# A change to a kernel

A Trainium2 kernel in raw Bass. Each change is traced through the code before it is run; then its result is given, and at the end why.

## The inputs

From the reference program:

~~~python
D_MODEL = 1024
BATCH = 1
SEQ = 512
DEPTH = 2
CHUNK = 64
N_MIXERS = 2
FOX_HEADS = 16
FOX_HEAD_DIM = D_MODEL // FOX_HEADS
FOX_Q_BLOCK = 128
FOX_IN = 3 * D_MODEL + FOX_HEADS
GLA_HEADS = 4
GLA_KEY_DIM = D_MODEL // 2
GLA_VAL_DIM = D_MODEL
GLA_DK = GLA_KEY_DIM // GLA_HEADS
GLA_DV = GLA_VAL_DIM // GLA_HEADS
GLA_GATE_RANK = 16
GLA_GATE_TAU = 16.0
GLA_IN = 2 * GLA_KEY_DIM + GLA_VAL_DIM + GLA_GATE_RANK + GLA_VAL_DIM
D_FF = 4 * D_MODEL
EPS = 1e-6
N_FOX_LAYERS = (DEPTH + 1) // 2
N_GLA_LAYERS = DEPTH // 2
kernel_name = 'fox_gla_hybrid_trunk'
_drawn_inputs = setup_inputs
def setup_inputs(seed: int = 0) -> dict:
    key = jax.random.key(seed)
    ks = jax.random.split(key, 14)
    D = D_MODEL
    nrm = jax.random.normal
    x = nrm(ks[0], (BATCH, SEQ, D), jnp.float32)
    fox_w_in = nrm(ks[1], (N_FOX_LAYERS, D, FOX_IN), jnp.float32) * D ** -0.5
    fox_b_f = jax.random.uniform(ks[2], (N_FOX_LAYERS, FOX_HEADS), jnp.float32, 0.0, 3.0)
    fox_w_out = nrm(ks[3], (N_FOX_LAYERS, D, D), jnp.float32) * D ** -0.5
    gla_w_in = nrm(ks[4], (N_GLA_LAYERS, D, GLA_IN), jnp.float32) * D ** -0.5
    gla_w_gate_up = nrm(ks[5], (N_GLA_LAYERS, GLA_GATE_RANK, GLA_KEY_DIM), jnp.float32) * GLA_GATE_RANK ** -0.5
    gla_b_gate = 0.1 * nrm(ks[6], (N_GLA_LAYERS, GLA_KEY_DIM), jnp.float32)
    gla_norm_g = 1.0 + 0.05 * nrm(ks[7], (N_GLA_LAYERS, GLA_DV), jnp.float32)
    gla_w_out = nrm(ks[8], (N_GLA_LAYERS, GLA_VAL_DIM, D), jnp.float32) * GLA_VAL_DIM ** -0.5
    mlp_w_up = nrm(ks[9], (DEPTH, D, D_FF), jnp.float32) * D ** -0.5
    mlp_w_down = nrm(ks[10], (DEPTH, D_FF, D), jnp.float32) * D_FF ** -0.5
    norm_mix_g = 1.0 + 0.05 * nrm(ks[11], (DEPTH, D), jnp.float32)
    norm_mlp_g = 1.0 + 0.05 * nrm(ks[12], (DEPTH, D), jnp.float32)
    norm_final_g = 1.0 + 0.05 * nrm(ks[13], (D,), jnp.float32)
    return {'x': x, 'fox_w_in': fox_w_in, 'fox_b_f': fox_b_f, 'fox_w_out': fox_w_out,
            'gla_w_in': gla_w_in, 'gla_w_gate_up': gla_w_gate_up, 'gla_b_gate': gla_b_gate,
            'gla_norm_g': gla_norm_g, 'gla_w_out': gla_w_out,
            'mlp_w_up': mlp_w_up, 'mlp_w_down': mlp_w_down,
            'norm_mix_g': norm_mix_g, 'norm_mlp_g': norm_mlp_g, 'norm_final_g': norm_final_g}
def setup_inputs(seed=0):
    import zlib
    import numpy as np
    out = dict(_drawn_inputs(seed))
    spreads = {}
    factors = {'gla_b_gate': 2.983, 'gla_norm_g': 3.142}
    for name, (base, spread) in spreads.items():
        noise = np.random.default_rng([zlib.crc32(name.encode()), seed]).standard_normal(out[name].shape)
        drawn = base * np.exp(spread * noise) if base else spread * noise
        out[name] = __import__('jax').numpy.asarray(drawn.astype(out[name].dtype))
    for name, factor in factors.items():
        out[name] = (out[name] * factor).astype(out[name].dtype)
    return out
~~~

## The kernel

This version passes the check below. Parts that the changes do not touch are left out, as marked.

~~~python
from contextlib import ExitStack
import concourse.bass as bass
from concourse import mybir
F32 = mybir.dt.float32
F32R = mybir.dt.float32r
BF16 = mybir.dt.bfloat16
I32 = mybir.dt.int32
U8 = mybir.dt.uint8
ALU = mybir.AluOpType
ACT = mybir.ActivationFunctionType
AX_X = mybir.AxisListType.X
ds = bass.ds
P = 128
S = 512
TB = S // P
# ... lines 16 to 22 stand in the diff
PAIRS = FOX_H // 2
GLA_H = 4
GLA_K = D // 2
DK = GLA_K // GLA_H
DV = D // GLA_H
RANK = 16
# ... lines 29 to 46 left out
V_U = ((0, 1), (3, 4))
QK_U = (2, 5, 6, 7, 8, 9, 10, 11)
# ... lines 49 to 51 left out
GROUPS = DFF // D
WINO_UNITS = 11
U0, U1, U2, U3, W11, T1, T2, W22, T3, W21, T4 = range(WINO_UNITS)
HI_SLOT = (0, 1, 3, 1, 2, 0, 1, 2, 0, 1, 2)
STAGE = (0, 1, 2, 0, 3, 3, 3, 0, 1, 2, 3)
# ... lines 57 to 61 left out
PRODUCTS = ((W11, A_11, 4), (T1, A_R1, 6), (T2, A_S2, 4), (W22, A_S4, 6), (T3, A_S3, 4), (W21, A_12, 2), (T4, A_22, 4))
SUMS = ((0, 0, 1), (2, 1, 1), (0, 1, -1), (0, 1, 1), (2, 1, -1), (0, 0, 1), (2, 0, 1))
HB = 2 * P
GLA_U = MLP0_U + GROUPS * WINO_UNITS
GLA_OUT_U = GLA_U + 3 * GLA_H
MLP1_U = GLA_OUT_U + 4
UNITS = MLP1_U + GROUPS * WINO_UNITS
GQK_U = (GLA_U, GLA_U + 4, GLA_U + 6, GLA_U + 9)
GV_U = ((GLA_U + 1, GLA_U + 2), (GLA_U + 7, GLA_U + 8))
GR_U = (GLA_U + 3, GLA_U + 5, GLA_U + 10, GLA_U + 11)
# ... lines 72 to 74 left out
LEFT_BY = {4: 1, 5: 2, 6: 5, 7: 6, 8: 5, 9: 7, 10: 8, 11: 9, 12: 10, 13: 11, 14: 12, 15: 4,
           GLA_U + 5: GLA_U + 3, GLA_U + 11: GLA_U + 9}
HALVES_OF = {1: ((7, 0),), 2: ((7, 1),), 3: ((8, 0),), 4: ((8, 1),), 5: ((9, 0),), 6: ((9, 1),), 7: ((10, 0),),
             8: ((10, 1),), 9: ((11, 0),), 10: ((11, 1),), 11: ((12, 0), (12, 1)), 12: ((13, 0), (13, 1)),
             14: ((14, 0), (14, 1))}
LOADS_AFTER = {0: (6, 8), 2: (7,), 4: (9,), 6: (10,), 8: (11,), 10: (12,), 12: (13,), 14: (14,)}
MOVES = 7
HALVED = (0, 7, 8, 9, 10, 11, 12, 13, 14)
def qk_bank(head):
    return 1 if head == 2 else 0
def goT_bank(k):
    return 2 + k if k in (2, 3) else 6 + k % 2 if k < OUT_EARLY else k % 2
def turn_banks(head):
    return (5, 6, 7) if head < FOX_H - 1 else (2, 3, 4)
def slot_of(c):
    if c < MLP0_U:
        return FOX_SLOT[c]
    return (c - GLA_U) % SLOTS
def loads_of(c):
    return 4 if c in QK_U else 2 if c in GQK_U else 1
def plain(c):
    return c < MLP0_U or GLA_U <= c < MLP1_U
def loaded(c, slot):
    earlier = sum(loads_of(u) for u in range(c + 1) if plain(u) and slot_of(u) == slot)
    return earlier + (c >= GLA_U) * GROUPS * LOADS_PER_SLOT[slot]
def wino_loaded(layer, unit):
    loads = [(u, slot) for u, slot, _ in WINO_LOADS]
    slot = dict(loads)[unit]
    of_slot = [u for u, at in loads if at == slot]
    return loaded((MLP0_U, MLP1_U)[layer] - 1, slot) + of_slot.index(unit) + 1, LOADS_PER_SLOT[slot], slot
# ... lines 105 to 117 left out
        self.eng, self.sem, self.n, self.turns = eng, sem, 0, 0
    def enter(self, turn, per):
        self.turns, self.per, self.at = turn * per, per, self.n
# ... lines 121 to 127 left out
def fox_gla_trunk(nc, x, fox_w_in, fox_b_f, fox_w_out, gla_w_in, gla_w_gate_up, gla_b_gate,
# ... lines 129 to 139 left out
    with ExitStack() as ctx:
        def sb(name, shape, dt=F32, at=ctx):
            return at.enter_context(nc.sbuf_tensor(name, shape, dt))
        def sem(name):
            return ctx.enter_context(nc.semaphore(name))
# ... lines 145 to 152 left out
        through = sb("through", [P, TB])
# ... lines 154 to 169 left out
        with ExitStack() as mem:
# ... lines 171 to 173 left out
            gain_rows = sb("gain_rows", [4 * KT, P], at=mem)
        with ExitStack() as mem:
# ... lines 176 to 185 left out
            qk_scale = sb("qk_scale", [P, 1], at=mem)
            bf_col = sb("bf_col", [FOX_H, 1], at=mem)
            least = sb("least", [P, TB], at=mem)
            rsum = sb("rsum", [P, TB], at=mem)
            rinv = sb("rinv", [P, TB], at=mem)
        with ExitStack() as mem:
            u_raw = sb("u_raw", [P, 2, 8 * HB], at=mem)
            u_hi3 = sb("u_hi3", [P, 3, 7 * HB], F32R, mem)
            u_lo3 = sb("u_lo3", [P, 3, 7 * HB], F32R, mem)
            ge = sb("ge", [P, P], at=mem)
        with ExitStack() as mem:
            o_all = sb("o_all", [P, TB, D], at=mem)
            gq = sb("gq", [P, S], at=mem)
            gk = sb("gk", [P, S], at=mem)
            gv = sb("gv", [P, TB, 2 * DV], at=mem)
            gb = sb("gb", [P, GLA_H, S], at=mem)
            decay = sb("decay", [P, 2, S], at=mem)
            ql = sb("ql", [P, 2, S], at=mem)
# ... lines 204 to 211 stand in the diff
            since = sb("since", [P, TB, P], at=mem)
            tailT = sb("tailT", [P, TB - 1, P], at=mem)
            state = sb("state", [P, TB - 1, DV], at=mem)
        bank = [ctx.enter_context(nc.psum_tensor(f"bank{i}", [P, S], F32)) for i in range(8)]
# ... lines 216 to 218 left out
        gup_loaded, gn_loaded, fgain_loaded = sem("gup_loaded"), sem("gn_loaded"), sem("fgain_loaded")
# ... lines 220 to 226 left out
        gla_filled, xor_filled, xor_made, xor_cut, masks_made = (
            sem("gla_filled"), sem("xor_filled"), sem("xor_made"), sem("xor_cut"), sem("masks_made"))
# ... lines 229 to 243 left out
        scores_done, least_made, exp_made, rinv_made = (
            sem("scores_done"), sem("least_made"), sem("exp_made"), sem("rinv_made"))
# ... lines 246 to 252 stand in the diff
            sem("gq_done"), sem("gk_done"), sem("gq_copied"), sem("gk_copied"))
        gate_done, g_abs, g_min, g_ln, gb_made = (
            sem("gate_done"), sem("g_abs"), sem("g_min"), sem("g_ln"), sem("gb_made"))
        gv_done, gv_copied, r_done, tanh_made, silu_made = (
            sem("gv_done"), sem("gv_copied"), sem("r_done"), sem("tanh_made"), sem("silu_made"))
# ... lines 258 to 267 left out
        def fp(ap):
            return ap.bitcast(F32)
# ... lines 270 to 273 left out
        def v_part(half, j, lo):
            part = vo_by_head[:, 1 + 4 * half:5 + 4 * half, j, :, :]
            return part[:, :, 1:3, :] if lo else part[:, :, 0:4:3, :]
        def o_part(head, lo):
            first = head % 2 * FOX_HD
            return vo[first:first + FOX_HD, head // 2, lo * S:(lo + 1) * S]
# ... lines 280 to 282 left out
        def u_parts(lo, j, first, last):
            three, slot = ((u_hi3, w_hi), (u_lo3, w_lo))[lo]
            return three[:, j, first * HB:last * HB] if j < 3 else slot[:, 3, first * HB:last * HB]
# ... lines 286 to 291 stand in the diff
            return ap.rearrange("p (c n) -> p c n", c=TB)
        def halves(ap, half):
            two = ap.rearrange("p (n two s) -> p n two s", two=2, s=half)
            return two[:, :, 0, :], two[:, :, 1, :]
        def cols(buf, slot, c, first=0):
# ... lines 297 to 304 left out
        def _(sp):
            def load(i, per, c, dst, src):
# ... lines 307 to 309 left out
                else:
                    late = 1 if c in (GLA_U, GLA_U + 2) else 0
                    sp.wait_ge(w_lo_made, c - SLOTS + 1 + late)
                sp.dma_start(dst, src).then_inc(w_loaded[slot_of(c)], 16)
            def rows_of(src, row, first, slot):
                return (w_stage[:, slot, :].rearrange("p (k n) -> p k n", k=KT // 2),
                        src[:, ds(row, KT // 2), first:first + S])
            def load_rows(i, per, c, src, row):
                for j in range(4):
                    load(i, per, c + j, *rows_of(src, row + (j % 2) * (KT // 2), (j // 2) * S, slot_of(c + j)))
            def load_fox(c):
# ... lines 321 to 325 left out
                elif c in QK_U:
                    pair = QK_U.index(c)
# ... lines 328 to 335 left out
                else:
                    half = 0 if c in V_U[0] else 1
                    kg = V_U[half].index(c)
                    load(0, 0, c, *rows_of(fox_in_d, kg * (KT // 2), 2 * D + half * S, slot_of(c)))
            def move_qk(h):
# ... lines 341 to 345 left out
                sp.dma_start(fp(qa[0:FOX_HD, par, :]), fp(qk_hi[q, :])).then_inc(qk_moved, 16)
                sp.dma_start(fp(qa[FOX_HD:P, par, :]), fp(qk_hi[q, :])).then_inc(qk_moved, 16)
                sp.dma_start(fp(ka[0:FOX_HD, par, :]), fp(qk_hi[k, :])).then_inc(qk_moved, 16)
                sp.dma_start(fp(kb[0:FOX_HD, par, :]), fp(qk_hi[k, :])).then_inc(qk_moved, 16)
                if h == 0:
                    sp.wait_ge(c_made, 2)
                sp.dma_start(fp(kb[FOX_HD:FOX_HD + 2, par, :]), fp(c2[h:h + 33:32, :])).then_inc(qk_moved, 16)
                sp.wait_ge(qk_lo_made, h + 1)
                sp.dma_start(fp(ka[FOX_HD:P, par, :]), fp(qk_lo[k, :])).then_inc(qk_moved, 16)
                sp.dma_start(fp(qb[0:FOX_HD, par, :]), fp(qk_lo[q, :])).then_inc(qk_moved, 16)
# ... lines 356 to 377 left out
            for c in range(GLA_U, GLA_OUT_U):
                if c in GQK_U:
                    a, to = GQK_U.index(c), cols(w_stage, slot_of(c), 2 * DK)
                    load(0, 0, c, to[:, :, 0:DK], gla_in_d[:, :, a * DK:(a + 1) * DK])
                    sp.dma_start(to[:, :, DK:2 * DK], gla_in_d[:, :, GLA_K + a * DK:GLA_K + (a + 1) * DK]).then_inc(
# ... lines 383 to 386 left out
                else:
                    pair = 0 if c in GV_U[0] else 1
# ... lines 389 to 399 left out
        def _(pool):
# ... lines 401 to 409 left out
            def mlp_norm(layer, n):
# ... lines 411 to 414 left out
                pool.tensor_tensor(mlp_minus[:], mlp_scale[:], minus_one[:], ALU.mult).then_inc(mlp_scale_made, 1)
            def gla_norm():
# ... lines 417 to 420 left out
                pool.tensor_tensor(only[:], ident[:].unsqueeze(1).to_broadcast([P, TB, P]),
                                   rstd[:].unsqueeze(2).to_broadcast([P, TB, P]), ALU.mult).then_inc(only_made, 1)
                pool.tensor_tensor(half_rstd, rstd[:], one_half[:], ALU.mult).then_inc(grstd_made, 1)
# ... lines 424 to 444 left out
            pool.memset(fp(qb[FOX_HD:FOX_HD + 2, :, :]), 1.0).then_inc(fox_consts_made, 1)
            mlp_norm(0, 1)
            pool.wait_ge(gate_lo_made, 1)
            pool.iota(xor, pattern=[[0, P]], base=0, channel_multiplier=1).then_inc(xor_filled, 1)
            pool.iota(other, pattern=[[1, P]], base=0, channel_multiplier=0).then_inc(xor_filled, 1)
# ... lines 450 to 458 stand in the diff
            pool.memset(ql[:], 0.0).then_inc(levels_zeroed, 1)
            pool.memset(kl[:], 0.0).then_inc(levels_zeroed, 1)
            for a in range(GLA_H):
                pool.wait_ge(tail_exp, a + 1)
                pool.wait_ge(gk_copied, a + 1)
                pool.tensor_tensor(tail[:], tail[:], by_block(gk[:])[:, 0:TB - 1, :], ALU.mult).then_inc(ktail_made, 1)
                pool.wait_ge(through_made, a + 1)
                pool.wait_ge(gq_copied, a + 1)
                pool.tensor_tensor(flat(since[:]), flat(since[:]), gq[:], ALU.mult).then_inc(qsince_made, 1)
                for j in range(2):
# ... lines 469 to 471 left out
                    pool.tensor_tensor(orstd[:, two], orstd[:, two], half_rstd[:, two], ALU.mult).then_inc(orstd_made, 1)
# ... lines 473 to 475 left out
        def _(act):
# ... lines 477 to 484 left out
            def split_hi(i, per, c):
                slot = slot_of(c)
                act.wait_ge(w_loaded[slot], loaded(c, slot) * 16)
                if c in LEFT_BY:
                    act.wait_ge(w_begun, LEFT_BY[c] + 1)
                elif c >= MLP0_U:
                    late = 1 if c in (GLA_U, GLA_U + 1, GLA_U + 2) else 0
                    act.wait_ge(w_begun, c - SLOTS + 2 + late)
                if c == FOX_OUT_U + 3:
                    act.wait_ge(o_done, FOX_H)
                act.activation(w_hi[:, slot, :], w_stage[:, slot, :], ACT.Copy).then_inc(w_hi_made, 1)
            def wino_hi(layer, g, unit):
                c = (MLP0_U, MLP1_U)[layer]
                act.wait_ge(w_begun, g * WINO_UNITS + (c + LEFT_FOR[unit] + 1))
                if unit in (T1, T2, T3, T4):
                    act.wait_ge(t_made, g * 4 + (layer * 4 * GROUPS + (T1, T3, T2, T4).index(unit) + 1))
# ... lines 501 to 503 left out
                act.activation(w_hi[:, HI_SLOT[unit], :], w_stage[:, STAGE[unit], :], ACT.Copy).then_inc(w_hi_made, 1)
            def first_up_hi(layer):
# ... lines 506 to 508 left out
                act.activation(w_hi[:, 0, :], w_stage[:, 0, :], ACT.Copy).then_inc(w_hi_made, 1)
            def split_hi_half(c, half):
# ... lines 511 to 516 left out
                act.activation(w_hi[:, slot, part], w_stage[:, slot, part],
                               ACT.Copy).then_inc(w_hi_made if half else w_hi_half, 1)
# ... lines 519 to 528 left out
            def last_norm():
                def right(t):
                    act.wait_ge(right_scaled, t + 1)
                    act.wait_ge(rstd_made, TB + t + 1)
                    act.activation(hn[:, t, S:D], hn[:, t, S:D], ACT.Copy, scale=rstd[:, t:t + 1]).then_inc(y_right, 1)
# ... lines 534 to 563 left out
            def mlp(layer, c):
# ... lines 565 to 573 left out
                def hi(g, j, first, last, of_sums):
# ... lines 575 to 578 left out
                    act.activation(u_parts(0, j, first, last), raw_parts(j, first, last), ACT.Copy).then_inc(u_hi_made, 1)
# ... lines 580 to 606 left out
                with act.Fori(0, GROUPS - 1) as g:
# ... lines 608 to 611 left out
                    act.activation(w_hi[:, HI_SLOT[U0], :], w_stage[:, STAGE[U0], :], ACT.Copy).then_inc(w_hi_made, 1)
# ... lines 613 to 618 left out
                else:
                    act.wait_ge(fgain_loaded, 16)
                    act.activation(fgain, fgain, ACT.Copy, scale=ROOT_D).then_inc(fgain_scaled, 1)
# ... lines 622 to 627 left out
            act.activation(gain[:].rearrange("p n k -> p (n k)"), bank[7][:, 0:4 * KT], ACT.Copy).then_inc(gain_made, 1)
# ... lines 629 to 636 left out
            act.dma_start(gate_w[:, 1, :, :],
                          gla_in_d[:, :, 2 * GLA_K + D:2 * GLA_K + D + RANK]).then_inc(gate_w_loaded, 16)
            split_hi(0, 0, 1)
            act.wait_ge(gate_w_loaded, 32)
            act.activation(gate_hi, gate_w[:], ACT.Copy).then_inc(gate_hi_made, 1)
            split_hi(0, 0, 2)
            def keep_v(half):
                for j, b in enumerate(V_BANKS[half]):
                    act.wait_ge(v_done, half * TB + j + 1)
                    act.activation(v_part(half, j, 0), bank[b][:].rearrange("p (i a d) -> p i a d", i=4, a=2),
                                   ACT.Copy).then_inc(v_hi_made, 1)
            def keep_qk(h):
# ... lines 649 to 653 left out
                act.activation(qk_hi[:], bank[qk_bank(h)][:], ACT.Copy, scale=qk_scale[:, 0:1]).then_inc(qk_hi_made, 1)
# ... lines 655 to 660 left out
            def normalise(h):
                act.wait_ge(rinv_made, h + 1)
                for t in (1, 0):
                    part = probs[:, OFF[t]:OFF[t] + (t + 1) * P]
                    act.activation(part, part, ACT.Copy, scale=rinv[:, t:t + 1]).then_inc(probs_act, 1)
            def keep_pT(h):
                for m, w in enumerate(WIDTH):
# ... lines 668 to 670 left out
                    act.activation(pT_hi[:, m * 512:m * 512 + w], bank[turn_banks(h)[m]][:, 0:w],
                                   ACT.Copy).then_inc(pT_hi_made, 1)
            def keep_o(h):
                act.wait_ge(o_done, h + 1)
                rows = slice(h % 2 * FOX_HD, (h % 2 + 1) * FOX_HD)
                act.activation(o_part(h, 0), bank[1][rows, :], ACT.Copy).then_inc(o_hi_made, 1)
            split_hi(0, 0, 3)
            keep_v(0)
            split_hi(0, 0, 4)
# ... lines 680 to 686 left out
            split_hi(0, 0, 5)
# ... lines 688 to 692 left out
            split_hi(0, 0, 6)
# ... lines 694 to 702 left out
                if head + 3 < FOX_H:
                    keep_qk(head + 3)
            out_slots(0, FOX_OUT_U)
# ... lines 706 to 718 stand in the diff
            for some in (slice(0, 1), slice(1, GLA_H)):
                act.wait_ge(g_abs, GLA_H)
                mine.then(act.activation(glog[:, some, :], glog[:, some, :], ACT.Exp, scale=-1.0))
                act.activation(glog[:, some, :], glog[:, some, :], ACT.Ln, bias=1.0).then_inc(g_ln, 1)
            def keep_v(pair, t):
                act.wait_ge(gv_done, pair * TB + t + 1)
                act.wait_ge(grstd_made, 1)
                if pair:
                    act.wait_ge(go_done, 4)
                act.activation(gv[:, t, :], bank[4 + (t if pair == 0 else t % 2)][:], ACT.Copy,
                               scale=rstd[:, t:t + 1]).then_inc(gv_copied, 1)
            def decays(a, lv):
                act.wait_ge(diff_made, a * LEVELS + lv)
                act.activation(decay[:, lv % 2, :], decay[:, lv % 2, :], ACT.Exp, scale=1.0 / TAU).then_inc(decay_made, 1)
            def tanhs(a, ts=range(TB)):
                act.wait_ge(grstd_made, 1)
# ... lines 735 to 740 left out
            def turn_tail(a):
                act.wait_ge(tail_turned, a + 1)
                act.activation(flat(tailT[:]), bank[2][:, 0:(TB - 1) * P], ACT.Copy).then_inc(tailT_made, 1)
            def keep_goT(k):
# ... lines 745 to 747 left out
                act.activation(hT_hi[:, k, :], bank[goT_bank(k)][:], ACT.Copy,
# ... lines 749 to 843 left out
        def _(pe):
# ... lines 845 to 886 left out
            def unit(i, per, c, shape=None, first=0):
# ... lines 888 to 953 left out
            def mlp(layer, c, adds):
# ... lines 955 to 959 left out
                def product(g, n):
                    unit, part, to = PRODUCTS[n]
                    split_of(g, WINO_UNITS, c + unit)
                    hi, lo = (b[:, HI_SLOT[unit], :].rearrange("p (k n) -> p k n", k=KT // 2) for b in (w_hi, w_lo))
# ... lines 964 to 1027 left out
            def project_qk(h, ks):
# ... lines 1029 to 1040 left out
                hi, lo = (w[:, slot_of(c), :].rearrange("p (k a n) -> p k a n", k=KT, a=2) for w in (w_hi, w_lo))
# ... lines 1042 to 1090 left out
            def out_early(t, ks):
                kg = ks[0] // 4
# ... lines 1093 to 1110 left out
            for head in range(FOX_H):
# ... lines 1112 to 1129 left out
                elif head == 14:
# ... lines 1131 to 1135 left out
            add_rows(0, 0, FOX_OUT_U, (o_hi, o_lo), lambda kg: pe.wait_ge(o_lo_made, 8 * kg + 8), True,
# ... lines 1137 to 1140 left out
            def project_gqk(a, part, ks, before=None):
                first = QK_BANK[0] if a == 0 else QK_BANK[1]
                w = [x[:, :, part * DK:(part + 1) * DK] for x in unit(0, 0, GQK_U[a], 2 * DK)]
                if (before or ks[0] == 0) and part == 0:
                    split_of(0, 0, GQK_U[a])
                    if a == 1:
                        pe.wait_ge(gv_copied, TB)
                    elif a:
                        pe.wait_ge(gk_copied, a)
                to = bank[first + part][:]
                for k in ks:
                    if before:
                        before(k)
                    mm = pe.matmul(to, w[0][:, k, :], hT_lo[:, k, :], start=(k == (ks[0] if before else 0)), stop=False)
                    if k == (ks[0] if before else 0) and part == 0:
                        mm.then_inc(w_begun, 1)
                    pe.matmul(to, w[0][:, k, :], hT_hi[:, k, :], start=False, stop=False)
                    mm = pe.matmul(to, w[1][:, k, :], hT_hi[:, k, :], start=False, stop=(k == (ks[-1] if before else KT - 1)))
                if before or ks[-1] == KT - 1:
                    mm.then_inc((gq_done, gk_done)[part], 1)
            def project_gv(pair, t, kg):
                c, b = GV_U[pair][kg], 4 + (t if pair == 0 else t % 2)
                if t == 0:
                    split_of(0, 0, c)
                if kg == 0:
                    if pair == 0:
                        pe.wait_ge(g_abs, t + 1)
                        pe.wait_ge(g_min, t + 1)
                    elif t < 2:
                        pe.wait_ge(silu_made, 2 * 2)
                    else:
                        pe.wait_ge(gv_copied, TB + t - 1)
                mm = block_of_tokens(bank[b][:], t, unit(0, 0, c), hT, range(4 * kg, 4 * kg + 4), kg == 0, kg == 1, t == 0)
                if kg:
                    mm.then_inc(gv_done, 1)
            def project_gr(a, t):
                if t == 0:
                    split_of(0, 0, GR_U[a])
                    pe.wait_ge(gv_copied, 2 if a < 2 else 2 * TB)
                    if a:
                        pe.wait_ge(silu_made, a * 2)
                mm = block_of_tokens(bank[4 + t // 2][:, (t % 2) * DV:(t % 2 + 1) * DV], t, unit(0, 0, GR_U[a], DV), hT,
                                     range(KT), True, True, t == 0)
                if t % 2:
                    mm.then_inc(r_done, 1)
            def level(a, lv):
# ... lines 1187 to 1189 left out
                else:
                    pe.wait_ge(gk_copied, a + 1)
                    pe.wait_ge(gq_copied, a + 1)
                    qs, ks = gq, gk
# ... lines 1194 to 1206 left out
            def outer(a):
                pe.wait_ge(tailT_made, a + 1)
                pe.wait_ge(gv_copied, TB if a < 2 else 2 * TB)
                for c in range(TB - 1):
                    mm = pe.matmul(bank[2 + c // 2][:, (c % 2) * DV:(c % 2 + 1) * DV], tailT[:, c, :],
                                   gv[:, c, a % 2 * DV:(a % 2 + 1) * DV], start=True, stop=True)
                mm.then_inc(kv_done, 1)
            def attend(a):
# ... lines 1215 to 1221 left out
                for c in range(TB):
                    mm = pe.matmul(to[c], attnT[:, c, :], gv[:, c, a % 2 * DV:(a % 2 + 1) * DV], start=False, stop=True,
# ... lines 1224 to 1226 left out
            def turn_go(k):
                if k < OUT_EARLY:
# ... lines 1229 to 1231 left out
                    elif k < 4:
# ... lines 1233 to 1241 left out
            def out_early(kg, t):
                ks = (range(4), range(4, OUT_EARLY))[kg]
                split_of(0, 0, GLA_OUT_U + kg)
                pe.wait_ge(goT_lo_made, ks[-1] + 1)
                if kg == 0 and t < 2:
                    pe.wait_ge(silu_made, 2 * GLA_H)
                elif kg == 0:
                    pe.wait_ge(goT_lo_made, OUT_EARLY)
                block_of_tokens(bank[4 + t][:], t, unit(0, 0, GLA_OUT_U + kg), hT, ks, kg == 0, False,
                                kg == 0 and t == 0)
# ... lines 1252 to 1266 stand in the diff
                project_gv(0, t, 0)
                project_gv(0, t, 1)
            level(0, 0)
# ... lines 1270 to 1284 left out
            project_gqk(1, 0, lo)
            level(0, 6)
            project_gqk(1, 0, hi)
            project_gqk(1, 1, lo)
            level(0, 7)
            project_gqk(1, 1, hi)
# ... lines 1291 to 1368 left out
            add_rows(0, 0, GLA_OUT_U, hT, lambda kg: pe.wait_ge(goT_lo_made, 4 * kg + 4), False,
# ... lines 1370 to 1373 left out
        def _(dve):
            mine = Steps(dve, dve_step)
            def split_lo(i, per, c):
                slot = slot_of(c)
                dve.wait_ge(w_hi_made, i * per + (c + 1))
                dve.tensor_tensor(w_lo[:, slot, :], w_stage[:, slot, :], fp(w_hi[:, slot, :]),
                                  ALU.subtract).then_inc(w_lo_made, 1)
            def wino_lo(layer, g, unit):
                c = (MLP0_U, MLP1_U)[layer]
                dve.wait_ge(w_hi_made, g * WINO_UNITS + (c + unit + 1))
                unit %= WINO_UNITS
                to, at = HI_SLOT[unit], STAGE[unit]
                dve.tensor_tensor(w_lo[:, to, :], w_stage[:, at, :], fp(w_hi[:, to, :]), ALU.subtract).then_inc(w_lo_made, 1)
# ... lines 1387 to 1398 left out
            def split_lo_half(c, half):
# ... lines 1400 to 1405 left out
                dve.tensor_tensor(w_lo[:, slot, part], w_stage[:, slot, part], fp(w_hi[:, slot, part]),
                                  ALU.subtract).then_inc(w_lo_made if half else w_lo_half, 1)
            def first_norm(t):
                dve.wait_ge(rstd_made, t + 1)
                dve.tensor_scalar(hn[:, t, :], h[:, t, :], rstd[:, t:t + 1], ROOT_D, ALU.mult,
                                  ALU.mult).then_inc(hn_made, 1)
            def scale_right(t):
                dve.wait_ge(fgain_scaled, 1)
                dve.wait_ge(squared, 7 * TB + t + 1)
                dve.tensor_tensor(hn[:, t, S:D], h[:, t, S:D], fgain[:, S:D], ALU.mult).then_inc(right_scaled, 1)
            def left(t):
                dve.wait_ge(rstd_made, TB + t + 1)
                dve.scalar_tensor_tensor(out=hn[:, t, 0:S], in0=h[:, t, 0:S], scalar=rstd[:, t:t + 1],
                                         in1=fgain[:, 0:S], op0=ALU.mult, op1=ALU.mult).then_inc(y_left, 1)
            def norm_lo(n):
                if n == 0:
                    dve.wait_ge(gain_made, 1)
                for k in range(KT):
# ... lines 1424 to 1426 left out
                    dve.scalar_tensor_tensor(out=hT_lo[:, k, :], in0=bank[k][:], scalar=gain[:, GAIN[n], k:k + 1],
                                             in1=fp(hT_hi[:, k, :]), op0=ALU.mult,
                                             op1=ALU.subtract).then_inc(hT_lo_made, 1)
            def late_lo(n, places):
                for i in places:
                    k = ORDER[n][i]
                    dve.wait_ge(hT_hi_made, n * KT + i + 1)
                    dve.scalar_tensor_tensor(out=hT_lo[:, k, :], in0=bank[turn_bank(n, k)][:],
                                             scalar=gain[:, GAIN[n], k:k + 1], in1=fp(hT_hi[:, k, :]),
                                             op0=ALU.mult, op1=ALU.subtract).then_inc(hT_lo_made, 1)
# ... lines 1437 to 1451 left out
            def mlp(layer, c, adds):
# ... lines 1453 to 1460 left out
                def lo(g, j, first, last, part):
                    dve.wait_ge(u_hi_made, g * U_PARTS + (parts + part))
                    dve.tensor_tensor(u_parts(1, j, first, last), raw_parts(j, first, last),
                                      fp(u_parts(0, j, first, last)), ALU.subtract).then_inc(u_lo_made, 1)
                def collect(g, n, ts=range(2)):
# ... lines 1466 to 1468 left out
                    for t in ts:
# ... lines 1470 to 1472 left out
                        dve.scalar_tensor_tensor(out=to, in0=bank[PRODUCTS[n][2] + t][:], scalar=scale, in1=to,
                                                 op0=ALU.mult, op1=ALU.add).then_inc(added, 1)
# ... lines 1475 to 1530 left out
            def make_masks():
# ... lines 1532 to 1534 left out
                for lv in range(1, LEVELS + 1):
                    half = P >> lv
                    mine.then(dve.tensor_scalar(ge[:], xor, float(half), None, ALU.is_ge))
                    dve.scalar_tensor_tensor(out=masks[:, lv - 1, :], in0=xor, scalar=float(2 * half), in1=ge[:],
                                             op0=ALU.is_lt, op1=ALU.mult).then_inc(masks_made, 1)
# ... lines 1540 to 1545 left out
            dve.tensor_tensor(gate_lo, gate_w[:], fp(gate_hi), ALU.subtract).then_inc(gate_lo_made, 1)
            split_lo(0, 0, 2)
            def keep_v(half):
                for j, b in enumerate(V_BANKS[half]):
                    dve.wait_ge(v_hi_made, half * TB + j + 1)
                    dve.tensor_tensor(v_part(half, j, 1), bank[b][:].rearrange("p (i a d) -> p i a d", i=4, a=2),
                                      fp(v_part(half, j, 0)), ALU.subtract).then_inc(v_lo_made, 1)
            def keep_qk(h):
                dve.wait_ge(qk_hi_made, h + 1)
                dve.scalar_tensor_tensor(out=qk_lo[:], in0=bank[qk_bank(h)][:], scalar=qk_scale[:, 0:1], in1=fp(qk_hi[:]),
                                         op0=ALU.mult, op1=ALU.subtract).then_inc(qk_lo_made, 1)
# ... lines 1557 to 1561 left out
            def normalise(h):
# ... lines 1563 to 1565 left out
                for t in (3, 2):
                    part = probs[:, OFF[t]:OFF[t] + (t + 1) * P]
                    dve.tensor_scalar(part, part, rinv[:, t:t + 1], None, ALU.mult).then_inc(probs_dve, 1)
            def keep_pT(h):
                for m, w in enumerate(WIDTH):
                    dve.wait_ge(pT_hi_made, h * 3 + m + 1)
                    dve.tensor_tensor(pT_lo[:, m * 512:m * 512 + w], bank[turn_banks(h)[m]][:, 0:w],
                                      fp(pT_hi[:, m * 512:m * 512 + w]), ALU.subtract).then_inc(pT_lo_made, 1)
            def keep_o(h):
# ... lines 1575 to 1577 left out
                dve.tensor_tensor(o_part(h, 1), bank[1][other, :], fp(o_part(h, 1)), ALU.add).then_inc(o_lo_made, 1)
# ... lines 1579 to 1583 left out
            dve.tensor_tensor(fg[:, 1, :], bank[4][LO_ROW:GATE_ROWS, :], fg[:, 0, :], ALU.add).then_inc(f_summed, 1)
# ... lines 1585 to 1587 left out
            mine.then(dve.tensor_tensor(fg[:, 1, :], fg[:, 1, :], fg[:, 0, :], ALU.subtract))
            mine.then(dve.memset(fg[:, 0, :], 1.0))
            mine.then(dve.tensor_tensor_scan(fg[:, 1, :], fg[:, 0, :], fg[:, 1, :], 0.0, ALU.mult, ALU.add))
            dve.tensor_copy(c2[0:FOX_H, :], fg[:, 1, :]).then_inc(c_made, 1)
            dve.wait_ge(c_made, 1)
            dve.tensor_tensor(c2[32:32 + FOX_H, :], fg[:, 1, :], fp(c2[0:FOX_H, :]), ALU.subtract).then_inc(c_made, 1)
# ... lines 1594 to 1610 left out
                    keep_qk(head + 3)
            add_slots(FOX_OUT_U, FOX_ADDS, 1, 0)
            late_lo(1, range(KT // 2, KT))
# ... lines 1614 to 1624 stand in the diff
                if a:
                    dve.wait_ge(level_kept, (a - 1) * (LEVELS + 1) + 1)
                    dve.wait_ge(ktail_made, a)
                    dve.wait_ge(qsince_made, a)
                    dve.wait_ge(ql_made, a * 2 * LEVELS)
                dve.scalar_tensor_tensor(out=by_block(gq[:]), in0=by_block(bank[first][:]), scalar=DK ** -0.5,
                                         in1=rstd_wide, op0=ALU.mult, op1=ALU.mult).then_inc(gq_copied, 1)
                dve.wait_ge(gk_done, a + 1)
                dve.tensor_tensor(by_block(gk[:]), by_block(bank[first + 1][:]), rstd_wide, ALU.mult).then_inc(gk_copied, 1)
            def gates(a):
                dve.wait_ge(g_min, a + 1)
                dve.wait_ge(g_ln, min(a, 1) + 1)
                mine.then(dve.tensor_tensor(gb[:, a, :], gb[:, a, :], glog[:, a, :], ALU.subtract))
                dve.wait_ge(gla_filled, 4)
                dve.tensor_tensor_scan(gb[:, a, :], flat(restart[:]), gb[:, a, :], 0.0, ALU.mult, ALU.add).then_inc(gb_made, 1)
            def differences(a, lv):
# ... lines 1641 to 1647 left out
                dve.tensor_tensor(to_left, middle, left, ALU.subtract).then_inc(half_diff, 1)
                dve.tensor_tensor(to_right, right, middle, ALU.subtract).then_inc(diff_made, 1)
            def decayed(a, lv):
# ... lines 1651 to 1653 left out
                dve.tensor_tensor(halves(ql[:, lv % 2, :], half)[1], halves(gq[:], half)[1], dr,
                                  ALU.mult).then_inc(ql_made, 1)
                dve.tensor_tensor(halves(kl[:, lv % 2, :], half)[0], halves(gk[:], half)[0], dl,
                                  ALU.mult).then_inc(ql_made, 1)
            def keep(a, lv):
                dve.wait_ge(level_done, a * (LEVELS + 1) + (lv + 1))
                got = by_block(bank[LEVEL_BANK[lv % 2]][:])
                if lv == 0:
                    dve.tensor_tensor(attnT, got, ident[:].unsqueeze(1).to_broadcast([P, TB, P]),
                                      ALU.mult).then_inc(level_kept, 1)
# ... lines 1664 to 1668 left out
            def tail_differences(a):
                b3 = by_block(gb[:, a, :])[:, 0:TB - 1, :]
                dve.tensor_tensor(tail[:], b3[:, :, P - 1:P].to_broadcast([P, TB - 1, P]), b3,
                                  ALU.subtract).then_inc(tail_diff, 1)
# ... lines 1673 to 1675 left out
            def silus(a):
                for j in range(2):
                    dve.wait_ge(tanh_made, a * TB + 2 * j + 2)
                    to = silu_of(a)[:, 2 * j:2 * j + 2, :]
                    dve.scalar_tensor_tensor(out=to, in0=to, scalar=1.0,
                                             in1=bank[4 + j][:].rearrange("p (t n) -> p t n", t=2), op0=ALU.add,
                                             op1=ALU.mult).then_inc(silu_made, 1)
            def states(a):
                dve.wait_ge(kv_done, a + 1)
                dve.tensor_copy(state[:, 0, :], bank[2][:, 0:DV]).then_inc(state_made, 1)
                for c in range(1, TB - 1):
                    dve.wait_ge(through_made, a + 1)
                    dve.wait_ge(state_made, a * (TB - 1) + c)
                    dve.scalar_tensor_tensor(out=state[:, c, :], in0=state[:, c - 1, :], scalar=through[:, c:c + 1],
                                             in1=bank[2 + c // 2][:, (c % 2) * DV:(c % 2 + 1) * DV],
                                             op0=ALU.mult, op1=ALU.add).then_inc(state_made, 1)
            def outputs(a):
                dve.wait_ge(silu_made, a * 2 + 2)
                for j in range(2):
                    dve.wait_ge(orstd_made, a * 2 + (j + 1))
                    for c in (2 * j, 2 * j + 1):
                        dve.scalar_tensor_tensor(out=o_all[:, c, a * DV:(a + 1) * DV],
                                                 in0=bank[2 + j][:, (c % 2) * DV:(c % 2 + 1) * DV],
                                                 scalar=orstd[:, c:c + 1], in1=silu_of(a)[:, c, :],
                                                 op0=ALU.mult, op1=ALU.mult).then_inc(go_made, 1)
            def keep_goT(k):
                dve.wait_ge(goT_hi_made, k + 1)
                dve.scalar_tensor_tensor(out=hT_lo[:, k, :], in0=bank[goT_bank(k)][:], scalar=gn[:, k % 2:k % 2 + 1],
# ... lines 1704 to 1710 stand in the diff
            gates(0)
            differences(0, 1)
            tail_differences(0)
# ... lines 1714 to 1718 left out
            for a in range(1, GLA_H):
                gates(a)
# ... lines 1721 to 1868 left out
~~~

## The check

Each version is built for the chip and then run in the instruction-level simulator with its race detector on. The run must end, and the outputs must be finite and agree with the reference within bounds. A version can fail by a data race, a semaphore race, a deadlock, NaN or inf, wrong values, a read of memory that it has not written, or a refusal by the build. The simulator fills memory that was never written with NaN and refuses most reads of bytes that still belong to an earlier tile.

## Change 1, to the kernel above

~~~diff
--- before.py
+++ after.py
@@ -16,7 +16,8 @@
 D = 1024
 KT = D // P
 EPS = 1e-6
-LO_ROW, GATE_ROWS, ONES_ROW = 32, 48, 64
+LO_ROW, GATE_ROWS = 32, 48
+Z_LO_ROW, UP_LO_ROW = 64, 96
 DFF = 4 * D
 FOX_H = 16
 FOX_HD = D // FOX_H
@@ -204,8 +205,8 @@
             kl = sb("kl", [P, 2, S], at=mem)
             restart = sb("restart", [P, TB, P], BF16, mem)
             with ExitStack() as gates:
-                zT = sb("zT", [ONES_ROW + 1, S], at=gates)
-                gup = sb("gup", [ONES_ROW + 1, GLA_K], at=gates)
+                zT = sb("zT", [P, S], F32R, gates)
+                gup = sb("gup", [P, GLA_K], F32R, gates)
                 only = sb("only", [P, TB, P], at=gates)
                 root = sb("root", [P, P], at=gates)
             tail = sb("tail", [P, TB - 1, P], at=mem)
@@ -246,7 +247,8 @@
         probs_act, probs_dve = sem("probs_act"), sem("probs_dve")
         probs_turned, pT_hi_made, pT_lo_made = sem("probs_turned"), sem("pT_hi_made"), sem("pT_lo_made")
         o_done, o_hi_made, o_lo_made = sem("o_done"), sem("o_hi_made"), sem("o_lo_made")
-        z_done, z_scaled = sem("z_done"), sem("z_scaled")
+        z_done, z_scaled, z_hi_made, z_lo_made = sem("z_done"), sem("z_scaled"), sem("z_hi_made"), sem("z_lo_made")
+        gup_hi_made, gup_lo_made = sem("gup_hi_made"), sem("gup_lo_made")
         only_made, wide_done, wide_copied, grstd_made = (
             sem("only_made"), sem("wide_done"), sem("wide_copied"), sem("grstd_made"))
         gq_done, gk_done, gq_copied, gk_copied = (
@@ -286,6 +288,7 @@
         def raw_parts(j, first, last):
             return u_raw[:, j % 2, first * HB:last * HB]
         glog, rstd_wide, attnT = o_all[:, :, 0:S], o_all[:, :, 3 * DV:3 * DV + P], o_all[:, :, 3 * DV + P:D]
+        gup_raw, z_raw = gk, gq[0:GATE_ROWS, :]
         def silu_of(a):
             return o_all[:, :, 2 * DV:3 * DV] if a < 2 else gb[:, 0:2, :].rearrange("p a (t n) -> p (a t) n", t=2)
         def by_block(ap):
@@ -450,9 +453,9 @@
             pool.wait_ge(xor_made, 1)
             select(xor, ALU.is_gt, 0.0, 0, [[1, P]], -1).then_inc(xor_cut, 1)
             pool.wait_ge(h_turned, 2 * KT)
-            pool.memset(gup[:], 0.0).then_inc(gla_filled, 1)
+            pool.memset(gup_raw[:], 0.0).then_inc(gla_filled, 1)
             pool.memset(root[:], 1.0).then_inc(gla_filled, 1)
-            pool.memset(zT[:], 1.0).then_inc(gla_filled, 1)
+            pool.memset(fp(zT[:]), 1.0).then_inc(gla_filled, 1)
             gla_norm()
             step(pool.memset(restart[:], 1.0))
             pool.memset(restart[:, :, 0:1], 0.0).then_inc(gla_filled, 1)
@@ -706,13 +709,21 @@
             late_norm(1, MLP0_ADDS)
             mlp(0, MLP0_U)
             act.wait_ge(gla_filled, 1)
-            for first in (0, LO_ROW):
-                act.dma_start(gup[first:first + RANK, :], gla_w_gate_up[0]).then_inc(gup_loaded, 16)
-            act.dma_start(gup[ONES_ROW:ONES_ROW + 1, :], gla_b_gate).then_inc(gup_loaded, 16)
-            for unit in range(GLA_U + 1, GR_U[0] + 1):
+            for first in (0, LO_ROW, Z_LO_ROW, UP_LO_ROW):
+                act.dma_start(gup_raw[first:first + RANK, :], gla_w_gate_up[0]).then_inc(gup_loaded, 16)
+            for row in (Z_LO_ROW + RANK, UP_LO_ROW + RANK):
+                act.dma_start(gup_raw[row:row + 1, :], gla_b_gate).then_inc(gup_loaded, 16)
+            for unit in range(GLA_U + 1, GR_U[0]):
                 split_hi(0, 0, unit)
             act.wait_ge(wide_done, 1)
             act.activation(rstd_wide, by_block(bank[2][:]), ACT.Copy).then_inc(wide_copied, 1)
+            act.wait_ge(gup_loaded, 96)
+            act.activation(gup[:], gup_raw[:], ACT.Copy).then_inc(gup_hi_made, 1)
+            split_hi(0, 0, GR_U[0])
+            act.wait_ge(gla_filled, 3)
+            act.wait_ge(z_scaled, 1)
+            act.activation(zT[0:GATE_ROWS, :], z_raw, ACT.Copy).then_inc(z_hi_made, 1)
+            act.activation(zT[UP_LO_ROW:UP_LO_ROW + RANK, :], z_raw[0:RANK, :], ACT.Copy).then_inc(z_hi_made, 1)
             for a in range(GLA_H):
                 act.wait_ge(gate_done, a + 1)
                 act.activation(glog[:, a, :], bank[4 + a][:], ACT.Abs).then_inc(g_abs, 1)
@@ -1252,15 +1263,16 @@
             lo, hi = range(KT // 2), range(KT // 2, KT)
             project_gqk(0, 0, ORDER[2], ready_late(2, GLA_ADDS))
             gate_tile(3, 1, lambda k: None).then_inc(z_done, 1)
-            project_gqk(0, 1, lo)
             pe.wait_ge(gla_filled, 2)
             pe.wait_ge(only_made, 1)
             for t in range(TB):
                 mm = pe.matmul(bank[2][:, t * P:(t + 1) * P], root[:], only[:, t, :], start=True, stop=True)
             mm.then_inc(wide_done, 1)
-            project_gqk(0, 1, hi)
-            pe.wait_ge(gup_loaded, 48)
-            pe.wait_ge(z_scaled, 1)
+            project_gqk(0, 1, range(KT))
+            pe.wait_ge(gla_filled, 3)
+            pe.wait_ge(gup_lo_made, 1)
+            pe.wait_ge(z_hi_made, 2)
+            pe.wait_ge(z_lo_made, 1)
             for a in range(GLA_H):
                 pe.matmul(bank[4 + a][:], gup[:, a * DK:(a + 1) * DK], zT[:], start=True, stop=True).then_inc(gate_done, 1)
             for t in range(2):
@@ -1614,11 +1626,17 @@
             mlp(0, MLP0_U, MLP0_ADDS)
             for unit in range(GLA_U + 1, GR_U[0]):
                 split_lo(0, 0, unit)
+            dve.wait_ge(gup_hi_made, 1)
+            dve.tensor_tensor(gup[UP_LO_ROW:UP_LO_ROW + RANK + 1, :], gup_raw[UP_LO_ROW:UP_LO_ROW + RANK + 1, :],
+                              fp(gup[UP_LO_ROW:UP_LO_ROW + RANK + 1, :]), ALU.subtract).then_inc(gup_lo_made, 1)
             dve.wait_ge(z_done, 1)
+            dve.wait_ge(wide_copied, 1)
+            dve.tensor_tensor(by_block(z_raw), by_block(bank[3][0:GATE_ROWS, :]), rstd_wide[0:GATE_ROWS],
+                              ALU.mult).then_inc(z_scaled, 1)
             dve.wait_ge(gla_filled, 3)
-            dve.wait_ge(wide_copied, 1)
-            dve.tensor_tensor(by_block(zT[0:GATE_ROWS, :]), by_block(bank[3][0:GATE_ROWS, :]), rstd_wide[0:GATE_ROWS],
-                              ALU.mult).then_inc(z_scaled, 1)
+            dve.wait_ge(z_hi_made, 1)
+            dve.tensor_tensor(zT[Z_LO_ROW:Z_LO_ROW + RANK, :], z_raw[0:RANK, :], fp(zT[0:RANK, :]),
+                              ALU.subtract).then_inc(z_lo_made, 1)
             def keep_qk(a):
                 first = QK_BANK[0] if a == 0 else QK_BANK[1]
                 dve.wait_ge(gq_done, a + 1)
@@ -1704,7 +1722,7 @@
                                          in1=fp(hT_hi[:, k, :]), op0=ALU.mult, op1=ALU.subtract).then_inc(goT_lo_made, 1)
             c = GLA_U
             for a in range(GLA_H):
-                dve.wait_ge(g_abs, a + 1)
+                dve.wait_ge(gate_done, a + 1)
                 dve.tensor_scalar(gb[:, a, :], bank[4 + a][:], 0.0, None, ALU.min).then_inc(g_min, 1)
             keep_qk(0)
             split_lo(0, 0, GR_U[0])
~~~

### Trace

1. The diff in order:
 - Constants: `ONES_ROW` gives way to `Z_LO_ROW=64` and `UP_LO_ROW=96`.
 - SBUF: `zT` and `gup` become `[P, 512]` F32R.
 - Semaphores: `z_hi_made`, `z_lo_made`, `gup_hi_made`, `gup_lo_made` are added.
 - Aliases: `gup_raw = gk`, `z_raw = gq[0:48]`.
 - Pool: memsets now go to `gup_raw` and `fp(zT)`.
 - ACT: six DMAs into `gup_raw`, a copy to `gup`, two copies to `zT`; `split_hi(GR_U[0])` moves later.
 - PE: the wide matmul into bank 2 moves ahead of all of `project_gqk(0, 1, …)`, and the waits before the gate matmuls change.
 - DVE: the low part of `gup`, `z_raw` from bank 3, the low part of `zT`.
 - DVE: the wait before `g_min` changes from `g_abs` to `gate_done` (banks 4 to 7).

2. Layout. Bytes per partition of `zT` and `gup` are 2048 each, as before, so there is no growth. Counting from the start of this memory: `o_all` 0–16384, `gq` to 18432, `gk` to 20480, `gv` to 28672, `gb` to 36864, `decay` to 40960, `ql` to 45056, `kl` to 49152, `restart` to 50176, `zT` to 52224, `gup` to 54272. The old `gup` overlaid `u_lo3` (37888–59392), while `gk` overlays `u_hi3` (16384–37888). Does the memset of `gk` at `h_turned >= 2 * KT` meet MLP readers? The lines that increment `h_turned` are left out. The same wait already guards `u_lo3`, and a product's matmuls consume both halves, so completed MLP sums cover both buffers. No printed line makes `u_hi3` later.

3. Rows of the gate product. `gup_raw` is zeroed, then filled at 0–15, 32–47, 64–79, 96–111, with the bias at 80 and 112. `zT` is 1.0 everywhere, then 0–47 hold the high z, 64–79 the low z, 96–111 the high z again. Rows 80 and 112 stay 1.0. Rows 48–63, 81–95 and 113–127 meet zero weights. `gup` 96–112 becomes raw minus high. The sum is up_hi·z_hi + up_hi·z_lo + up_lo·z_hi + bias_hi + bias_lo, the intended product; the missing low part of rows 32–47 is a correction of a correction.

4. Legality. The DVE subtraction on `gup` has both inputs at partition 96, 17 rows. The one on `zT` has inputs both at partition 0 and output at 64, 16 rows. ACT copies from partition 0 to 96, 16 rows. Both matmul operands are F32R, N=512, one bank. Nothing here puts two SBUF inputs in different quadrants.

5. Loads. Four plus two DMAs give 6·16 = 96, and `act.wait_ge(gup_loaded, 96)` is the full total, so no partial count can satisfy it. The memset precedes them through `gla_filled, 1`. ACT writes all `gup`, then `gup_hi_made`; DVE waits for it and rewrites 96–112; PE waits for `gup_lo_made`. That chain is closed.

6. The z chain. DVE writes `z_raw` after `z_done` and `wide_copied`, incrementing `z_scaled`. ACT waits for it and for `gla_filled, 3`, writes both high copies, reaching `z_hi_made` = 2. DVE waits for 1, which is the copy into rows 0–47 that it reads. PE waits for 2 and for `z_lo_made`. `keep_qk(0)` later overwrites `gq` and `gk`: could ACT still be reading `z_raw`? DVE has by then passed `gate_done >= 4`, and PE issued those matmuls after `z_hi_made, 2`. Closed.

7. Deadlock. Order is: PE wide matmul, `wide_done`, ACT `rstd_wide`, `gup` copy, `split_hi(GR_U[0])`, then DVE `z_scaled`, ACT high, DVE low, PE gates. The moved split needs unit `GLA_U` begun, which happens in `project_gqk(0, 0, …)` before `wide_done`. The wide matmul itself needs only Pool. DVE's `gup_lo` needs `gup_hi_made`, which needs DMAs and `wide_done`, neither of which depends on that DVE step. No cycle. `project_gqk(0, 1, range(KT))` still starts at k=0, stops at 7 and increments `gk_done` once.

8. `zT` is overlaid by `tail` (50176–51712). `tail_differences(0)` follows the g_min loop on DVE, hence follows `gate_done` = 4. The PE reads are finished; the overlay is ordered under the new wait as well.

9. The changed wait: who else touches bank `4 + a` then? ACT runs `act.wait_ge(gate_done, a + 1)` and `act.activation(glog[:, a, :], bank[4 + a][:], ACT.Abs).then_inc(g_abs, 1)`. DVE now runs `dve.wait_ge(gate_done, a + 1)` and `dve.tensor_scalar(gb[:, a, :], bank[4 + a][:], 0.0, None, ALU.min).then_inc(g_min, 1)`.
 - a=0: both are released by `gate_done` = 1 and read all 128 partitions and 512 columns of bank 4.
 - a=2: `gate_done` = 3, both may read bank 6.
 - a=3: `gate_done` = 4, both may read bank 7.

10. Is there any other order between the pair? ACT's Abs waits on nothing from `g_min`. DVE's last wait on ACT before the loop is `z_hi_made, 1`, which lies before the Abs. The waits `g_abs` and `g_min` in `project_gv` bind only PE, and `gates(a)` waits on `g_ln` after the reads. The removed `g_abs, a + 1` was the only edge. The outputs `glog` and `gb` are distinct, so data dependence is absent and only the bank is shared. The Trainium skill's page "PSUM — Partial Sum Buffer" says that ScalarE and VectorE on one bank and quadrant together collide even when both read, and that the hardware does not arbitrate.

11. Overlap in time: ACT has nothing between `z_hi_made` = 2 and the loop; DVE has only the 16-row subtraction, which PE awaits before the first gate matmul. Both engines therefore sit waiting when `gate_done` reaches 1. Each read of 512 columns lasts hundreds of nanoseconds, so bank 4 is read by both at once on practically any schedule.

12. Weighing: layout, loads, aliases and progress all close. The unordered ACT and DVE reads of banks 4 to 7 remain open, and are met at a=0, before any output exists. The forecast is a data race in the form of a PSUM bank conflict; the residual chance is that the detector tolerates two reads.

Verdict before the run: it fails with a data race (chance of passing: 12 in 100).

### Result

The version failed with a data race.

~~~text
PsumBankConflict: PSUM bank conflict (core 0): Activation READ(bank4) and the earlier DVE READ(bank4) both use PSUM bank 4, partitions 0-31, and nothing orders them: the earlier instruction is DVE instruction #508 and engine Activation is only synchronized with DVE instructions through #507.
Prior Instruction I-8045 : DVE TensorScalarPtr wait:S[gate_done]>=1 out=[dt.float32@gb_set:[[2048, 128], [1, 512]]] in=[dt.float32@bank4_set:[[512, 128], [1, 512]], 0] op0=AluOpType.min reverse0=False op1=AluOpType.bypass reverse1=False apply_transpose=False is_tensor_scalar_addr=False is_scalar_tensor_tensor=False is_tensor_tensor_scan=False negate_second_output=False  update:S[g_min]++1
Current Instruction I-1451 : ACT Activation wait:S[gate_done]>=1 out=[dt.float32@o_all_set:[[4096, 128], [1, 512]]] in=[dt.float32@bank4_set:[[512, 128], [1, 512]], 0, 1, 0] func=ActivationFunctionType.Abs  update:S[g_abs]++1
~~~

## Trying a fix

Steps 9 and 10 found this fault. The message's DVE #508 is the `ALU.min` read of bank 4 and the Activation is the `ACT.Abs` read, both released by `gate_done` >= 1; ACT knows DVE only through #507. A repair must order each pair again, and restoring `g_abs, a + 1` does that.

~~~diff
--- before.py
+++ after.py
@@ -1723,5 +1723,5 @@
             c = GLA_U
             for a in range(GLA_H):
-                dve.wait_ge(gate_done, a + 1)
+                dve.wait_ge(g_abs, a + 1)
                 dve.tensor_scalar(gb[:, a, :], bank[4 + a][:], 0.0, None, ALU.min).then_inc(g_min, 1)
             keep_qk(0)
~~~

`g_abs` reaches a + 1 only when the Abs of head a has completed, so each DVE read of bank 4 + a follows the ACT read. It also implies `gate_done`, so the overwrites of `zT`, `gq` and `gk` stay behind the gate matmuls. ACT's Abs waits for nothing in this DVE loop, so no cycle arises. The remaining risk is a second fault hidden behind the first, in the new aliases, the `u_hi3` overlay or the moved split. Chance of passing: 82 in 100.

The patched version passed the check.

The pass confirms that ordering each `ALU.min` behind its `ACT.Abs` removes the conflict, and that no second fault appears in the check; the patched version was not run on a chip. The patch cures the fault with the one wait per head that the code needs. It gives up the overlap of the two reads of each bank, and with it one line of the change; the split of `gup` and `zT` stays. No other printed place needs the same mend.

## Why change 1 failed

The deciding rule is in the Trainium skill's page "PSUM — Partial Sum Buffer": two engines on one PSUM bank and quadrant must be ordered, reads included. Before the change, `dve.wait_ge(g_abs, a + 1)` protected these lines. A chip would be harmed wherever the two reads overlap in time: the page gives ScalarE-read with VectorE-read collisions as error 1004 with mostly wrong data.

The trace in hindsight. The trace's verdict was right, and steps 9 and 10 decided it. Step 2 rests partly on left-out lines, those that increment `h_turned`. Step 7's claim that the moved split needs unit `GLA_U` begun rests on `SLOTS`, whose value is not printed. Step 11's overlap in time is an estimate; the checker needed only the missing order. The result settles step 12's doubt, since the detector does reject two reads. The patched version keeps the new `zT`, `gup` and alias lines and passes, which supports steps 3 to 8 in the simulator.

To carry over. When a change swaps a wait on another engine's semaphore for the producer's, check whether both engines then access one PSUM bank and quadrant, even if both only read. The removed wait may have carried the bank order and no data.
